# A change to a kernel

A Trainium2 kernel in Tile. Each change is traced through the code before it is run; then its result is given, and at the end why.

## The inputs

From the reference program:

~~~python
D_MODEL = 1024
BATCH = 1
SEQ = 128
DEPTH = 1
DEC_BATCH = 1
DEC_SEQ = 512
PAST_LEN = 128
GRID_W = 64
ML_HEADS = 4
ML_DIM = 1024
ML_HEAD_DIM = ML_DIM // ML_HEADS
SC_DIM = 1024
CONV_W = 3
D_FF = 2816
CHUNK = 128
N_MOD = 9
N_DIR = 2
EPS = 1e-6
Q_OFF = 0
K_OFF = Q_OFF + ML_DIM
V_OFF = K_OFF + ML_DIM
O_OFF = V_OFF + ML_DIM
IG_OFF = O_OFF + ML_DIM
FG_OFF = IG_OFF + N_DIR * ML_HEADS
B_OFF = FG_OFF + N_DIR * ML_HEADS
C_OFF = B_OFF + SC_DIM
X_OFF = C_OFF + SC_DIM
GML_OFF = X_OFF + SC_DIM
GSC_OFF = GML_OFF + D_MODEL
IN_COLS = GSC_OFF + D_MODEL
kernel_name = "hybrid_mlstm_shortconv_diffusion_step"
_drawn_inputs = setup_inputs
def setup_inputs(seed: int = 0) -> dict:
    key = jax.random.key(seed)
    ks = jax.random.split(key, 24)
    f32 = jnp.float32
    D = D_MODEL
    def nrm(k, shape, s):
        return jax.random.normal(k, shape, f32) * s
    fbias = jnp.tile(jnp.linspace(3.0, 6.0, ML_HEADS, dtype=f32), N_DIR)
    return {
        'x_prompt': nrm(ks[0], (BATCH, SEQ, D), 1.0),
        'x_sample': nrm(ks[1], (DEC_BATCH, DEC_SEQ, D), 1.0),
        'state_C': nrm(ks[2], (DEC_BATCH, DEPTH, N_DIR, ML_HEADS, ML_HEAD_DIM, ML_HEAD_DIM), 0.5),
        'state_n': nrm(ks[3], (DEC_BATCH, DEPTH, N_DIR, ML_HEADS, ML_HEAD_DIM), 0.5),
        'state_m': nrm(ks[4], (DEC_BATCH, DEPTH, N_DIR, ML_HEADS), 1.0),
        'c': nrm(ks[5], (DEC_BATCH, D), 1.0),
        'c_ctx': nrm(ks[6], (D,), 1.0),
        'w_mod': nrm(ks[7], (DEPTH, D, N_MOD * D), 0.5 * D ** -0.5),
        'b_mod': nrm(ks[8], (DEPTH, N_MOD * D), 0.02),
        'norm_g': 1.0 + nrm(ks[9], (DEPTH, 3, D), 0.02),
        'ffn1_w1': nrm(ks[10], (DEPTH, D, 2 * D_FF), D ** -0.5),
        'ffn1_w2': nrm(ks[11], (DEPTH, D_FF, D), D_FF ** -0.5),
        'w_in': nrm(ks[12], (DEPTH, D, IN_COLS), D ** -0.5),
        'b_in': nrm(ks[13], (DEPTH, IN_COLS), 0.02).at[:, FG_OFF:B_OFF].add(fbias),
        'conv_w': nrm(ks[14], (DEPTH, CONV_W, SC_DIM), CONV_W ** -0.5),
        'conv_b': nrm(ks[15], (DEPTH, SC_DIM), 0.02),
        'ml_norm': 1.0 + nrm(ks[16], (DEPTH, ML_DIM), 0.02),
        'w_ml_out': nrm(ks[17], (DEPTH, ML_DIM, D), ML_DIM ** -0.5),
        'w_sc_out': nrm(ks[18], (DEPTH, SC_DIM, D), SC_DIM ** -0.5),
        'w_o': nrm(ks[19], (DEPTH, D, D), D ** -0.5),
        'ffn2_w1': nrm(ks[20], (DEPTH, D, 2 * D_FF), D ** -0.5),
        'ffn2_w2': nrm(ks[21], (DEPTH, D_FF, D), D_FF ** -0.5),
        'final_norm': 1.0 + nrm(ks[22], (D,), 0.02),
    }
def setup_inputs(seed=0):
    import zlib
    import numpy as np
    out = dict(_drawn_inputs(seed))
    spreads = {}
    factors = {'state_n': 5.871, 'state_m': 3.057, 'conv_b': 8.0, 'ml_norm': 8.0, 'final_norm': 2.824}
    for name, (base, spread) in spreads.items():
        noise = np.random.default_rng([zlib.crc32(name.encode()), seed]).standard_normal(out[name].shape)
        drawn = base * np.exp(spread * noise) if base else spread * noise
        out[name] = __import__('jax').numpy.asarray(drawn.astype(out[name].dtype))
    for name, factor in factors.items():
        out[name] = (out[name] * factor).astype(out[name].dtype)
    return out
~~~

## The kernel

This version passes the check below. Parts that the changes do not touch are left out, as marked.

~~~python
from contextlib import ExitStack
import concourse.bass as bass
import concourse.tile as tile
from concourse import mybir
from concourse._compat import with_exitstack
F32 = mybir.dt.float32
F32R = mybir.dt.float32r
AF = mybir.ActivationFunctionType
OP = mybir.AluOpType
P = 128
D = 1024
KT = 8
# ... lines 13 to 15 left out
NCH = T // P
DFF = 2816
NFF = DFF // P
NH = 4
# ... lines 20 to 35 left out
def mixer_step(ctx: ExitStack, tc: tile.TileContext, x_prompt, x_sample, state_C, state_n, state_m,
# ... lines 37 to 40 left out
    V, A, G, PE = nc.vector, nc.scalar, nc.gpsimd, nc.tensor
    pool = lambda name, **kw: tc.tile_pool(name=name, bufs=1, **kw)
    cst = ctx.enter_context(pool("cst"))
    ring = ctx.enter_context(pool("ring"))
# ... lines 45 to 71 left out
            rtile[n] = ring.tile([P, 1024], F32, name="wr", bufs=RAWB)
# ... lines 73 to 112 left out
    def run(prog):
        for el in prog:
# ... lines 115 to 122 left out
            for o in el["ops"]:
                o = dict(o, base=base, raws=[base + r for r in o["raws"]])
                mine.append(o)
# ... lines 126 to 132 left out
        for el in prog:
# ... lines 134 to 151 left out
    def weave(main, extra):
        n, m = len(main), len(extra)
        e = 0
        out = []
        for i, el in enumerate(main):
            el = dict(el, fill=[])
            out.append(el)
            while e < m and e * n < (i + 1) * m:
                if extra[e]["raws"] or out[-1] is not el:
                    out.append(extra[e])
                else:
                    el["fill"].append(extra[e])
                e += 1
        return out + extra[e:]
# ... lines 166 to 210 left out
    def pair_steps(order, ev, spare_v):
# ... lines 212 to 216 left out
        for name in order:
# ... lines 218 to 235 left out
            elif name == "S3":
                prod(name, S["c"], False)
                S["c22"] = t3()
                if spare_v:
# ... lines 240 to 247 left out
            else:
                prod(name, S["c"], False)
                late.append(lambda: ev(1, 0, S["c"][:, :HT]))
                late.append(lambda: ev(1, 1, S["c22"]))
            yield
    def pair_el(load1, load2, ev, e1=None, spare_v=False):
        po = pair_ops(e1=e1)
        def emit():
            nf = len(fill)
            for i, _ in enumerate(pair_steps(ORDER, ev, spare_v)):
                relax(7 - i)
                drain(nf - nf * (i + 1) // 7)
        return dict(element([load1, load2], [po[name] for name in ORDER], emit), pair=True)
    def tile_ops(nk, t=0):
        out = []
        for k0 in range(0, nk, 4):
            n = min(4, nk - k0) * P
            out.append({"raws": [0], "n": n,
# ... lines 266 to 278 left out
    def head_el(blocks, chain, work, mid=()):
# ... lines 280 to 283 left out
        def emit():
# ... lines 285 to 303 left out
            for k in range(KT):
                if k == 4:
                    for t in range(3):
                        w[t].append(op())
# ... lines 308 to 340 left out
    def halves_el(loads, nk, acts, ev, after):
        per = (nk + 3) // 4
        def emit():
# ... lines 344 to 347 left out
            for m in range(len(loads)):
                w = [op() for _ in range(per)]
                ws.append(w)
# ... lines 351 to 397 left out
    G.iota(jp, pattern=[[1, P]], base=0, channel_multiplier=-1)
# ... lines 399 to 414 left out
    at = 0
# ... lines 416 to 509 left out
    def mod_mid(ch, half):
        us, fs = mod_half(ch, half)
        els = []
        for i, (load, emit) in enumerate(us):
            def go(w, emit=emit, last=(i == 3)):
                emit(w)
                if last:
                    soon.append(fs[0])
                    lazy.extend(fs[1:])
            els.append(dict(element([load], [], go), calm=True))
        return els
    def mod_dve(ch, halves, wide):
        units = []
        for half in halves:
            hold_ = {}
            for kq in range(4):
                fns = []
                for i in range(2):
                    for k in range(2):
# ... lines 529 to 539 left out
                        fns.append(fn)
# ... lines 541 to 553 left out
                units.append((mod_load(ch, half, kq), fns, [red, fin] if kq == 3 else []))
        return units
    def with_units(main, units, spare=0):
# ... lines 557 to 560 left out
        for i, el in enumerate(main):
            el = dict(el, raws=list(el["raws"]), fill=list(el.get("fill", ())))
            now, post = post[:1], post[1:]
            while e < m and e * n < (i + 1) * m:
                load, fns, more = units[e]
                at_ = len(el["raws"])
                el["raws"].append(load)
                for j, fn in enumerate(fns):
# ... lines 569 to 573 left out
                    el["fill"].append(step(go))
# ... lines 575 to 577 left out
            out.append(el)
# ... lines 579 to 636 left out
    def diags(pieces):
        out = []
        for rc, c0, c1, dst in pieces:
            dg = tp.tile([P, P], F32, name="dg", bufs=6)
            V.tensor_scalar(dg[:, :c1 - c0], ident[:, c0:c1], rc, None, op0=OP.mult)
            out.append((dg, c1 - c0, dst))
# ... lines 643 to 717 left out
    def add_x(m, h, ps, g, last):
# ... lines 719 to 723 left out
        if last:
            SQ.append(lambda: square(m, h))
# ... lines 726 to 731 left out
    def ffn(w1, w2, g, lists, head_of, e1=None):
        head, els, f0 = [], [], 0
        for size in GROUPS:
            U = {}
            grp = []
            for j in range(size):
                sa = {}
                def ev(mi, h, src, sa=sa, j=j, U=U):
# ... lines 740 to 742 left out
                    else:
# ... lines 744 to 748 left out
                        lazy.append(put_u)
# ... lines 750 to 752 left out
                else:
                    grp.append(pair_el(*p, e1 if f0 == 0 else None))
# ... lines 755 to 760 left out
            if last:
                w2s.append(halves_el([ld(m) for m in range(2, KT)], size, acts,
                                     lambda m, h, ps: add_x(m + 2, h, ps, g, True), lists))
            els.append((grp, w2s))
# ... lines 765 to 823 left out
    def first_head(blocks):
# ... lines 825 to 841 left out
        def emit():
# ... lines 843 to 866 left out
            w[2].append(op())
# ... lines 868 to 871 left out
            def uncap():
                ptr["cap"] = 1 << 20
                for t in range(2):
                    w[t].append(op())
# ... lines 876 to 938 left out
    prog = [step(early_up), step(consts_in)] + [step(first(ch)) for ch in range(NCH)]
    prog += [step(first_rows), uel[0], step(consts_in2), step(rows_fn(0)), step(rows_fn(1))]
    sc_ = [step(first_scale(h, k)) for h, k in [(h, k) for h in (0, 1) for k in range(4)] +
           [(h, k) for h in (0, 1) for k in range(4, 8)]]
    prog += sc_[:3] + uel[1:2] + [step(early_low)] + sc_[3:6] + uel[2:3] + sc_[6:8] + uel[3:4] + fsc[:1] + sc_[8:10]
    prog += uel[4:5] + fsc[1:] + sc_[10:12] + uel[5:6] + sc_[12:14] + uel[6:7] + sc_[14:16] + uel[7:8] + fsh
    prog += [step(gain(0, SC1, 0, 4))]
    ptr["cap"] = 0
    head, els = ffn(ffn1_w1, ffn1_w2, G1, after_lists(1, SHM), first_head)
    prog += [head] + with_units(els[0][0], mod_units(G1)) + [step(lambda: relax(0)), step(half_gate(G1))]
# ... lines 949 to 953 left out
    prog.append(step(open_ma))
# ... lines 955 to 958 left out
    prog += with_units(main + w2s[:-1], mod_dve(SHM, (0, 1), ma_wide) + mod_dve(SCM, (0, 1), ma_wide) +
                   mod_dve(SH2, (0,), ma_wide), 2)
    prog += [step(gain(1, SCM)), step(lambda: PO["ma_x"].close()), w2s[-1]]
# ... lines 962 to 997 left out
    def open_h1():
        PO["h1"] = mx.enter_context(pool("h1"))
# ... lines 1000 to 1124 left out
    HD = [dict() for _ in range(NH)]
    def q_pair(h, nm_, off):
        S = HD[h]
        def ev(mi, hf, src):
            col0 = off + h * DH + mi * P
            if hf == 0 or (nm_, mi) not in S:
                if nm_ in "qk":
                    S[nm_, mi] = xp.tile([P, T], F32, name="x", bufs=KT)
                else:
                    S[nm_, mi] = PO["h1"].tile([P, T], F32, name=nm_, bufs=2)
# ... lines 1135 to 1144 left out
    def w_load_(h, ch):
        def f():
            w = HD[h]["w", ch] = PO["h1"].tile([P, 2, P], F32, name="wt", bufs=5)
# ... lines 1148 to 1157 left out
    def head_steps(h):
        S = HD[h]
        els = []
        add = lambda *fs: els.append(step(lambda: [f() for f in fs]))
# ... lines 1162 to 1252 left out
        def rs_begin():
            x = S["ss"]
            w = S["rs"] = PO["mlp"].tile([P, 2, NCH], F32, name="hrs")
# ... lines 1256 to 1259 left out
        def rs_iter():
            x, y, t = S["ss"], S["rs"][:, 0], S["rs"][:, 1]
# ... lines 1262 to 1264 left out
        def hnorm():
            for ch in range(NCH):
                V.tensor_scalar(S["hs"][:, ch, :], S["hs"][:, ch, :], S["rs"][:, 0, ch:ch + 1], None, op0=OP.mult)
# ... lines 1268 to 1279 left out
        none = lambda: None
        S["tail"] = [rs_iter, lambda: (rs_iter(), rs_iter()), hnorm, none, r_out(0), r_out(1)]
        out = HD[h - 1]["tail"] if h else [none] * 6
        add(begin, v_tok(0), out[0])
        add(w_add(h, 2), v_tok(1), w_load_(h, 4), out[1])
        add(w_exp(h, 0), out[2])
        add(w_exp(h, 1), w_add(h, 3), scores(0))
        add(w_exp(h, 2), w_add(h, 4), scores(1), v_tok(2))
        add(w_exp(h, 3), out[4], scores(2), k_tok(0, 0, 1))
        add(w_exp(h, 4), out[5], v_tok(3), scores(3))
        add(v_tok(4), hs_in, scores(4))
        add(num(0, 0), upd(0, 0), k_tok(1, 0))
        add(num(0, 1), sq_(0), upd(0, 1), k_tok(4, 1))
        add(num(1, 0), upd(1, 0))
        add(num(4, 1), upd(4, 1), k_tok(2, 0))
        add(num(2, 0), upd(2, 0), k_tok(3, 1))
        add(num(3, 1), upd(3, 1), k_tok(3, 0))
        add(num(3, 0), sq_(3), upd(3, 0), k_tok(2, 1))
        add(num(2, 1), sq_(2), upd(2, 1))
        add(num(4, 0), sq_(4))
        add(num(1, 1), sq_(1))
        add(rs_begin)
        if h + 1 == NH:
            add(S["tail"].pop(0))
            add(S["tail"].pop(0))
        if h + 1 < NH:
            for ch in range(4):
                els[13 + ch] = both(els[13 + ch], w_load_(h + 1, ch))
            for ch in range(2):
                els[16 + ch] = both(els[16 + ch], w_add(h + 1, ch))
        return els
    def both(el, f):
        return step(lambda: (el["emit"](), f()))
    def open_ml():
        PO["rw"].close()
        mp = PO["mlp"] = mx.enter_context(pool("mlp"))
        PO["vt"] = mp.tile([P, NCH, DH + 1], F32, name="vt")
        G.memset(PO["vt"][:, :, DH:], 1.0)
    def close_ml():
        mx.close()
    gd = dr.tile([KT, P, T], F32, name="gd")
    def gml_pair(m):
        def ev(mi, h, src):
            t = t3()
            A.activation(t, src, AF.Tanh, scale=0.5, bias=halves[:, HG, m + mi:m + mi + 1])
            G.dma_start(gd[m + mi][:, hsl(h)], t)
        return z_load(GML_OFF + m * P), z_load(GML_OFF + (m + 1) * P), ev
    CV = {}
    def cx_pair(m):
        def ev(mi, h, src):
            if mi == 0:
                CV["c", h] = t = t3()
                A.activation(t, src, AF.Identity, bias=bias(C_OFF + m * P))
                return
            u = CV["c", h]
            V.scalar_tensor_tensor(u, src, bias(X_OFF + m * P), u, op0=OP.add, op1=OP.mult)
            if h == 0:
                CV[m] = xp.tile([P, T], F32, name="x", bufs=KT)
            uc = CV[m][:, hsl(h)]
            w0, w2 = col("cw", m), col("cw", 2 * KT + m)
            def mid():
                A.activation(uc, u, AF.Identity, scale=col("cw", KT + m), bias=col("cb", m))
            def side(o, i, lo, hi, w):
                def f():
                    a, b = (o[:, :, 1:], i[:, :, :-1]) if lo else (o[:, :, :-1], i[:, :, 1:])
                    V.scalar_tensor_tensor(a, b, w, a, op0=OP.mult, op1=OP.add)
                return f
            segs = [(uc, u)] if h else [(uc[:, P:], u[:, P:])]
            segs = [(a.rearrange("p (r w) -> p r w", w=GW), b.rearrange("p (r w) -> p r w", w=GW))
                    for a, b in segs]
            if h == 0:
                segs.append((uc[:, None, :P], u[:, None, :P]))
            lazy.insert(h, mid)
            for o, i in segs:
                lazy.extend([side(o, i, True, False, w0), side(o, i, False, True, w2)])
        return z_load(C_OFF + m * P), z_load(X_OFF + m * P), ev
    h0 = head_q(0)
    chain, work = right_chain(1, SHM)
    prog.append(head_el([(gate_load, gate_ev)] + blocks_of(h0[0]) + blocks_of(h0[1]), chain, work,
                        mod_mid(GM, 0)))
# ... lines 1360 to 1371 stand in the diff
            jobs = [cx_pair(0), o_pair, cx_pair(1)]
        prog += weave([pair_el(*j) for j in jobs], head_steps(h))
    def n_out():
        p = aux()
        PE.transpose(p[:16, :P], nout, ident)
        t = tp.tile([16, P], F32, name="nrow")
        V.tensor_copy(t, p[:16, :P])
        G.dma_start(dap(new_n, 0, [[P, 16], [1, P]]), t)
    m2 = ExitStack()
    def open_m2():
        close_ml()
        PO["b"] = m2.enter_context(pool("b"))
    RB, PB, YB = {}, {}, {}
    def bpair():
        return (PO["b"].tile([P, HT], F32R, name="Bh", bufs=16), PO["b"].tile([P, HT], F32R, name="Bl", bufs=16))
    RT = {}
    def r_load(j):
        def f():
            RT[j] = xp.tile([P, T], F32, name="x", bufs=KT)
            G.dma_start(RT[j], rd[j])
        return f
    def r_in(j):
        def f():
            for h in range(2):
                hi, lo = RB[j, h] = bpair()
                raw_, g = RT[j][:, hsl(h)], halves[:, HM, j:j + 1]
                A.activation(hi, raw_, AF.Copy, scale=g)
                V.scalar_tensor_tensor(lo, raw_, g, f32(hi), op0=OP.mult, op1=OP.subtract)
        return f
    GM_T = {}
    def g_load(m):
        def f():
            GM_T[m] = xp.tile([P, T], F32, name="x", bufs=KT)
            G.dma_start(GM_T[m], gd[m])
        return f
    def ml_ev(m):
        def ev(h, ps):
            t = GM_T[m][:, hsl(h)]
            V.scalar_tensor_tensor(t, t, 1.0, ps, op0=OP.add, op1=OP.mult)
            if h == 1:
                G.dma_start(td[m], GM_T[m])
        return ev
    def bg_pair(m):
        def ev(mi, h, src):
            uc = CV[m + mi][:, hsl(h)]
            V.scalar_tensor_tensor(uc, src, bias(B_OFF + (m + mi) * P), uc, op0=OP.add, op1=OP.mult)
            def put_b():
                PB[m + mi, h] = bpair()
                split(uc, *PB[m + mi, h])
            lazy.append(put_b)
        return z_load(B_OFF + m * P), z_load(B_OFF + (m + 1) * P), ev
    GS = [None] * KT
    def gsc_pair(m):
        def ev(mi, h, src):
            if h == 0:
                GS[m + mi] = xp.tile([P, T], F32, name="x", bufs=KT)
            A.activation(GS[m + mi][:, hsl(h)], src, AF.Sigmoid, bias=bias(GSC_OFF + (m + mi) * P))
        return z_load(GSC_OFF + m * P), z_load(GSC_OFF + (m + 1) * P), ev
    TL = {}
    def t_in(m):
        def f():
            for h in range(2):
                TL[m, h] = t = t3()
                G.dma_start(t, td[m][:, hsl(h)])
        return f
    YO = (("11", "21"), ("T3", "T4"))
    def sc_ev(m):
        def ev(h, ps):
            g = GS[m][:, hsl(h)]
            t = TL[m, h]
            V.tensor_mul(g, ps, g)
            V.scalar_tensor_tensor(t, t, 0.5, g, op0=OP.mult, op1=OP.add)
            if h == 0:
                return
            for i in range(2):
                YB[m, i] = hpair(YO[i][m // 4])
                split(TL[m, i], *YB[m, i])
            if m:
                x_in(m - 1)
        return ev
    def x_in(m):
        X[m] = xp.tile([P, T], F32, name="x", bufs=KT)
        G.dma_start(X[m], xd[m])
    def m_wide():
        return [xp.tile([P, T], F32, name="x", bufs=KT)[:, :512]]
    def h_wide():
        return [hpool(o).tile([P, HT], F32, name="H" + o + "h", bufs=4)[:, :256] for o in ("T1", "T2")]
    def open_u2():
        m2.close()
        open_u()
    rs = list(HD[NH - 1]["tail"])
    for j in range(3):
        rs[j] = (lambda f, j: lambda: (f(), r_load(j)()))(rs[j], j)
# ... lines 1465 to 1471 stand in the diff
    prog.append(step(g_load(0)))
# ... lines 1473 to 1479 stand in the diff
    sc = [plain_el(w_load(w_sc_out, 0, KT, m * P, D), KT, lambda k, h: PB[k, h], sc_ev(m)) for m in range(KT)]
    for m in range(KT - 1):
        sc[m]["fill"] = [step(t_in(m + 1))]
    wo = [plain_el(w_load(w_o, 0, KT, m * P, D), KT, y_acts, lambda h, ps, m=m: add_x(m, h, ps, GM, True))
          for m in range(5)]
    wo[0] = dict(wo[0], first=[lambda: x_in(KT - 1), open_u2])
    prog += with_units(sc + wo, mod_dve(SC2, (0, 1), h_wide) + mod_dve(G2, (1,), h_wide), 1)
    prog += [step(gain(2, SC2))]
    prog.append(halves_el([w_load(w_o, 0, KT, m * P, D) for m in range(5, KT)], KT, y_acts,
                          lambda m, h, ps: add_x(m + 5, h, ps, GM, True), after_lists(2, SH2)))
    FN, YT = [], {}
    def fn_in():
        for q in range(4):
            t = hpool(OPS_H[q]).tile([P, HT], F32, name="H" + OPS_H[q] + "h", bufs=4)
            G.dma_start(t[:, :256], dap(final_norm, q * 256, [[0, P], [1, 256]]))
            FN.append(t)
    def y_part(m, h):
        def f():
            p = aux()
            for i, a in enumerate(PIECES[h]):
                PE.transpose(p[:, i * P:(i + 1) * P], X[m][:, a:a + P], ident)
            q = m // 2
            for i in range(3):
                if h:
                    if m == 0:
                        YT[1, i] = ring.tile([P, 1024], F32, name="wr", bufs=RAWB)
                    V.tensor_mul(YT[1, i][:, m * P:(m + 1) * P], p[:, i * P:(i + 1) * P],
                                 FN[q][:, (m % 2) * P:(m % 2 + 1) * P])
                    continue
                if m % 2 == 0:
                    YT[h, i, q] = hpool(OPS_H[q]).tile([P, HT], F32,
                                                       name="H" + OPS_H[q] + "h", bufs=4)
                V.tensor_mul(YT[h, i, q][:, (m % 2) * P:(m % 2 + 1) * P], p[:, i * P:(i + 1) * P],
                             FN[q][:, (m % 2) * P:(m % 2 + 1) * P])
        return f
    def y_out():
        r = stats(0)
        for i, a in enumerate(PIECES[0]):
            for q in range(4):
                t = YT[0, i, q]
                if q % 2:
                    A.activation(t[:, :256], t[:, :256], AF.Copy, scale=r[:, i:i + 1])
                else:
                    V.tensor_scalar(t[:, :256], t[:, :256], r[:, i:i + 1], None, op0=OP.mult)
        for i, a in enumerate(PIECES[0]):
            p0 = 64 if i == 2 else 0
            for q in range(4):
                dst = dap(y_prompt, q * 256, [[D, P], [1, 256]]) if a == 0 else \
                    dap(y_sample, (a + p0 - P) * D + q * 256, [[D, P - p0], [1, 256]])
                nc.sync.dma_start(dst, YT[0, i, q][p0:, :256])
    def y_last():
        r = stats(1)
        for i in (0, 2, 1):
            t, a, n = YT[1, i], PIECES[1][i], 64 if i == 1 else P
            V.tensor_scalar(t[:, 384:], t[:, 384:], r[:, i:i + 1], None, op0=OP.mult)
            A.activation(t[:, :384], t[:, :384], AF.Copy, scale=r[:, i:i + 1])
            nc.sync.dma_start(dap(y_sample, (a - P) * D, [[D, n], [1, D]]), t[:n, :])
    YQ = []
    def y_after(h, i):
        while len(YQ) > 1:
            YQ.pop(0)()
    def y_rest():
        stats_first()
        while YQ:
            YQ.pop(0)()
    def y_queue(m, h):
        YQ.append(y_part(m, h))
        if m == KT - 1 and h == 0:
            YQ.append(y_out)
    PO["y"] = y_queue
    head, els = ffn(ffn2_w1, ffn2_w2, G2, y_after, lambda bl: head_el(bl, *right_chain(2, SH2), mod_mid(G2, 0)))
    prog += [head] + els[0][0] + [step(half_gate(G2))]
    for i in range(3):
        prog += els[i][1] + els[i + 1][0]
    prog += [step(fn_in), step(lambda: PO.update(yon=True))] + els[3][1]
    prog += [step(y_rest), step(y_last)]
    run(prog)
    PO["u_x"].close()
_INS = ['x_prompt', 'x_sample', 'state_C', 'state_n', 'state_m', 'c', 'c_ctx', 'w_mod', 'b_mod',
        'norm_g', 'ffn1_w1', 'ffn1_w2', 'w_in', 'b_in', 'conv_w', 'conv_b', 'ml_norm', 'w_ml_out',
        'w_sc_out', 'w_o', 'ffn2_w1', 'ffn2_w2', 'final_norm']
_OUTS = [(1, 128, 1024), (1, 512, 1024), (1, 1, 2, 4, 256, 256), (1, 1, 2, 4, 256), (1, 1, 2, 4)]
def kernel(**inputs):
# ... lines 1563 to 1567 left out
    for name in _INS:
        a = np.ascontiguousarray(inputs[name])
        arrays[f"in_{name}_dram"] = a
        args.append(nc.dram_tensor(f"in_{name}_dram", a.shape, mybir.dt.from_np(a.dtype),
                                   kind="ExternalInput").ap())
    for i, shape in enumerate(_OUTS):
        args.append(nc.dram_tensor(f"out_{i}_dram", shape, F32, kind="ExternalOutput").ap())
# ... lines 1575 to 1578 left out
~~~

## The check

Each version is built for the chip and then run in the instruction-level simulator with its race detector on. The run must end, and the outputs must be finite and agree with the reference within bounds. A version can fail by a data race, a semaphore race, a deadlock, NaN or inf, wrong values, a read of memory that it has not written, or a refusal by the build. The simulator fills memory that was never written with NaN and refuses most reads of bytes that still belong to an earlier tile. Tile gives a tile its slot at its first write; tiles of one tag take their slots in the order in which the code first writes them, while other ready work may be reordered; a deadlock over slots is found when the kernel is built.

## Change 1, to the kernel above

~~~diff
--- before.py
+++ after.py
@@ -1360,12 +1360,12 @@
     prog += [step(spill_x), step(close_u), step(halve), step(open_h1)]
     gate, NG = gates(), 38
     h1 = head_q(1)
-    prog += weave([pair_el(*j, spare_v=True) for j in (h0[2], gml_pair(0), h1[0], h1[1])],
+    prog += weave([pair_el(*j, spare_v=True) for j in (h0[2], gml_pair(0), gml_pair(2), h1[0], h1[1])],
                   [step(lambda: next(gate, None))] * NG + [step(open_ml)])
     for h in range(NH):
         o_pair = q_pair(h, "o", O_OFF)
         if h == 0:
-            jobs = [gml_pair(2), h1[2], o_pair]
+            jobs = [gml_pair(4), h1[2], o_pair]
         elif h + 1 < NH:
             jobs = head_q(h + 1) + [o_pair]
         else:
@@ -1465,7 +1465,7 @@
     rs += [n_out, lambda: None, open_m2]
     rs += [lambda j=j: (r_in(j)(), r_load(j + 3)() if j + 3 < KT else None) for j in range(KT)]
     rs = [step(f) for f in rs]
-    prog += weave([pair_el(*gml_pair(m), spare_v=True) for m in (4, 6)], rs)
+    prog += weave([pair_el(*j, spare_v=True) for j in (gml_pair(6), cx_pair(2))], rs)
     ml = [plain_el(w_load(w_ml_out, 0, KT, m * P, D), KT, lambda k, h: RB[k, h], ml_ev(m)) for m in range(KT)]
     for m in range(KT):
         ml[m]["fill"] = [step(g_load(m + 1))] if m + 1 < KT else []
@@ -1473,7 +1473,7 @@
     prog += with_units(ml, mod_dve(GM, (1,), m_wide) + mod_dve(SH2, (1,), m_wide))
     for m in range(0, KT, 2):
         if m:
-            prog += [pair_el(*cx_pair(m), G), pair_el(*cx_pair(m + 1), G)]
+            prog += [pair_el(*cx_pair(i), G) for i in (m, m + 1) if i > 2]
         prog.append(pair_el(*bg_pair(m), G, spare_v=True))
     prog += weave([pair_el(*gsc_pair(m)) for m in range(0, KT, 2)], [step(lambda: None)] * 3 + [step(t_in(0))])
     y_acts = lambda k, h: YB[k, h]
~~~

### Trace

1. The hunks, in diff order.
 - First weave: `gml_pair(2)` is added with `spare_v=True`. This touches `gd[2]`, `gd[3]`, `t3()` tiles and the spread of 39 fill steps.
 - Head 0 jobs: `gml_pair(2)` becomes `gml_pair(4)`, touching `gd[4]`, `gd[5]`.
 - `rs` weave: mains (4, 6) become `gml_pair(6), cx_pair(2)` without `spare_v`. `CV[2]`, a tag "x" tile of 8 slots, is made before the `ml` block.
 - Later loop: the pairs are filtered by `if i > 2`.

2. Coverage of `gd`. The calls are now m = 0, 2 (first weave), 4 (head 0) and 6 (`rs` weave), and each writes `gd[m + mi]` for mi 0 and 1. Rows 0 to 7 are each written once, in two halves. `g_load(0)` stands after the `rs` weave and `g_load(7)` is a fill of `ml[6]`. Every row's pair is in the program before its load, and rows 6 and 7 are one pair earlier than before. This closes.

3. Coverage of `CV`. `cx_pair(0)` and `cx_pair(1)` stay with the last head, and `cx_pair(2)` is in the `rs` weave. In the loop, m = 2 gives i = 3 only, m = 4 gives 4 and 5, m = 6 gives 6 and 7. `bg_pair(2)` reads `CV[2]` and `CV[3]`, both made earlier. None is missing or made twice.

4. First weave by hand: n = 5, m = 39 (38 gates and `open_ml`). The condition `e * 5 < (i + 1) * 39` stops at e = 8, 16, 24, 32, 39, so fills are 8, 8, 8, 8, 7. The old counts were 10, 10, 10, 9. `step` items carry no raws here, so they enter `el["fill"]`. Does `open_ml` close `PO["rw"]` before a gate has run? No: it is item 38, after all gates, still in the fill of `h1[1]`. `gml_pair(2)` takes no "x" tile, so the eight q and k tiles of heads 0 and 1 are undisturbed.

5. `rs` weave by hand. `S["tail"]` loses two items for the last head, leaving 4; adding 3 and 8 gives 15. With n = 2, e stops at 8 and then 15. The first main gets the four tail steps, `n_out`, the empty step, `open_m2` and `r_in(0)`; the second gets `r_in(1)` to `r_in(7)`. This split equals the old one. Does `cx_pair(2)` use a pool that `open_m2` closed? Its tiles are `t3()` and `xp`; `xp` also serves the later `g_load`, and `t3()` serves the later `t_in`, so neither pool is closed there.

6. Can "x" run out of its 8 slots? During the `r_in` steps, RT holds at most j to j+3, four tiles; with `CV[0..2]` that is at most 7. In `ml`, the three CV tiles, `GM_T[m]`, `GM_T[m+1]` and the two `m_wide` tiles of a half make 7, and more if two halves' wide tiles overlap. The accumulator's lifetime inside `mod_dve` is partly left out, yet `m_wide` returns one tile a call and `fin` ends a half. A strict rotation is not the scheme, since slots come from the free ones. By the GS block the CV tiles end in `split`. No cycle appears.

7. Late work of `cx_pair(2)`. `late.append(lambda: ev(1, 0, S["c"][:, :HT]))` defers the mi = 1 calls past the pair, now to what follows the `rs` weave rather than into another pair. Is the deferred list served there? The code of `plain_el` is left out. The old `gml_pair(6)` stood in that same place, with deferred calls that write `gd[7]` ahead of `g_load(7)`, a dependency of content, so calls were served there. Any `lazy` side step still waiting is taken by `relax(7 - i)` in `bg_pair(0)`, whose last call has argument 1, and `cx_pair(3)` follows before `CV[2]` is read.

8. Order inside the convolution. `lazy.insert(h, mid)` places each `mid` ahead of sides appended afterwards, so each half of `uc` is written before its sides accumulate. `u` is captured by the closure, so `cx_pair(3)` replacing `CV["c", h]` harms nothing. The half boundary is inside the same steps as for `cx_pair(1)`.

9. Operand rules. `V.scalar_tensor_tensor(u, src, bias(...), u)` has at most one PSUM input, which the Trainium skill's PSUM page permits on VectorE. No GpSimd PSUM access is added: dropping `G` as `e1` gives the default that `cx_pair(0)` takes. Bias and `col` rows were needed by `cx_pair(0)` already.

10. Weighing. The riskiest new access is the longer life of `CV[2]` across `ml`; the count of 7 against `bufs=KT` likely closes it, with the hidden `plain_el` as the residual doubt. Values are computed by the same expressions. The forecast is a pass.

Verdict before the run: it passes the check (chance of passing: 85 in 100).

### Result

The version passed the check. It also gave the right result on a Trainium2 chip.

## Why change 1 passed

A near version deadlocked:

~~~text
DeadlockException: Deadlock detected!
Tile Bh_10893 (needed by I-10895, InstActivation from kernel.py::1398) is waiting for a slot of tag 'Bh' (without tag= or offset=, a tile's tag is its name) of pool 'b' (bufs=16); all of that tag's slots are held by Bh_10679, Bh_10683, Bh_10716, Bh_10720, Bh_10747, Bh_10751, Bh_10777, Bh_10781, Bh_10804, Bh_10808, Bh_10835, Bh_10839, Bh_10861, Bh_10865, Bh_10869, Bh_10889.
Tile wr_10981 (needed by I-10982, InstDMACopy from kernel.py::458) is waiting for a slot of tag 'wr' (without tag= or offset=, a tile's tag is its name) of pool 'ring' (bufs=5); all of that tag's slots are held by wr_10523, wr_10731, wr_10761, wr_10818, wr_10979.
[cut]
~~~

From that version to this one:

~~~diff
--- before.py
+++ after.py
@@ -1466,5 +1466,5 @@
     rs += [lambda j=j: (r_in(j)(), r_load(j + 3)() if j + 3 < KT else None) for j in range(KT)]
     rs = [step(f) for f in rs]
-    prog += weave([pair_el(*j, spare_v=True) for j in (gml_pair(6), bg_pair(0))], rs)
+    prog += weave([pair_el(*j, spare_v=True) for j in (gml_pair(6), cx_pair(2))], rs)
     ml = [plain_el(w_load(w_ml_out, 0, KT, m * P, D), KT, lambda k, h: RB[k, h], ml_ev(m)) for m in range(KT)]
     for m in range(KT):
@@ -1474,6 +1474,6 @@
     for m in range(0, KT, 2):
         if m:
-            prog += [pair_el(*cx_pair(m), G), pair_el(*cx_pair(m + 1), G)]
-            prog.append(pair_el(*bg_pair(m), G, spare_v=True))
+            prog += [pair_el(*cx_pair(i), G) for i in (m, m + 1) if i > 2]
+        prog.append(pair_el(*bg_pair(m), G, spare_v=True))
     prog += weave([pair_el(*gsc_pair(m)) for m in range(0, KT, 2)], [step(lambda: None)] * 3 + [step(t_in(0))])
     y_acts = lambda k, h: YB[k, h]
~~~

The break to fear is the tag "Bh", which `bpair()` gives `bufs=16`. `r_in(j)` makes `RB[j, h]` for 8 j and 2 h, exactly 16, and every `ml` element reads `RB[k, h]` over k up to `KT`, so none is finished with before the last `ml` element reads it. `bg_pair(m)` makes 4 more through `put_b`, read only by `sc` after `ml`.

The near version put `bg_pair(0)` in the `rs` weave. That asks for 20 of 16, and `ml`, which alone frees `RB`, cannot finish. The message shows it: `Bh_10893`, needed by an InstActivation, waits while 16 "Bh" tiles hold every slot. Counted on from the hunk that starts at line 1360, line 1398 is `A.activation(hi, raw_, AF.Copy, scale=g)` in `r_in`. The waiting tile is thus one of the 16 `RB` tiles, so at least one of the 16 holders is a `PB` tile. The "wr" wait is likely a consequence.

Here `cx_pair(2)` takes that place, and its printed lines allocate "x" and `t3()` tiles, no "Bh". `prog.append(pair_el(*bg_pair(m), G, spare_v=True))` runs for m = 0 after `ml`, as in the original kernel, where that order protected the same 16 slots.

The rule is from the code and the message: tiles held until a later consumer must fit `bufs`.

The trace in hindsight. Step 6 decided the forecast with the "x" count: 4 `RT` plus `CV[0..2]` makes at most 7 of 8. It did not count "Bh", the tag that stopped the near version; step 3 named `bg_pair` only for its reads of `CV`.

Step 1 is false: "without `spare_v`". The line reads `pair_el(*j, spare_v=True) for j in (gml_pair(6), cx_pair(2))`, so `cx_pair(2)` gets `spare_v=True`, which `cx_pair(0)` did not. Step 9 compared only `e1`.

Step 7 rested on the left-out `plain_el` and `relax`, step 6 partly on the left-out `mod_dve`, and step 4 on `step`. The pass settles these for the simulator, and the chip gave the right result.

To carry over. When a pair that allocates from a fixed-size tag is moved ahead of the block that frees that tag, count every tile held at once against `bufs`: here 16 `RB` tiles plus 4 from `bg_pair(0)` against 16 "Bh" slots.
